# A change to a kernel

A Trainium2 kernel in Tile for eight cores. Each change is traced through the code before it is run; then its result is given, and at the end why.

## The inputs

From the reference program:

~~~python
D_MODEL = 1024
BATCH = 1
SEQ = 1024
DEPTH = 2
GRID_W = 64
CTX_LEN = 256
EPS = 1e-6
ROPE_BASE = 10000.0
CONV_CH = 256
CONV_K = 31
RET_HEADS = 4
RET_DK = 64
RET_DV = 64
RET_CHUNK = 64
MLA_HEADS = 8
MLA_Q_RANK = 256
MLA_KV_RANK = 128
MLA_NOPE = 64
MLA_ROPE = 32
MLA_V = 64
D_MIX = CONV_CH + RET_HEADS * RET_DV + MLA_HEADS * MLA_V
PROJ_SIZES = (2 * CONV_CH, RET_HEADS * RET_DK, RET_HEADS * RET_DK, RET_HEADS * RET_DV, RET_HEADS * RET_DV,
              MLA_Q_RANK, MLA_KV_RANK, MLA_ROPE)
D_IN = 2 * CONV_CH + 2 * RET_HEADS * RET_DK + 2 * RET_HEADS * RET_DV + MLA_Q_RANK + MLA_KV_RANK + MLA_ROPE
D_FF = ((8 * D_MODEL // 3 + 255) // 256) * 256
ATTN_BLOCK = 128
kernel_name = "hybrid_conv_retention_mla_dit_block"
_drawn_inputs = setup_float32
def setup_float32(seed: int = 0) -> dict:
    key = jax.random.key(0)
    ks = iter(jax.random.split(key, 32))
    L = DEPTH
    def nrm(shape, scale):
        return jax.random.normal(next(ks), shape, jnp.float32) * scale
    def gain(n):
        return 1.0 + nrm((L, n), 0.02)
    base = jnp.log1p(-jnp.power(2.0, -5.0 - jnp.arange(RET_HEADS, dtype=jnp.float32)))
    return {
        "x": nrm((BATCH, SEQ, D_MODEL), 1.0),
        "c": nrm((BATCH, D_MODEL), 1.0),
        "ctx": nrm((BATCH, CTX_LEN, D_MODEL), 1.0),
        "c_ctx": nrm((D_MODEL,), 1.0),
        "mod_w": nrm((L, D_MODEL, 6 * D_MODEL), 0.5 * D_MODEL ** -0.5),
        "mod_b": nrm((L, 6 * D_MODEL), 0.02),
        "pre1_g": gain(D_MODEL),
        "post1_g": gain(D_MODEL),
        "pre2_g": gain(D_MODEL),
        "post2_g": gain(D_MODEL),
        "w_in": nrm((L, D_MODEL, D_IN), D_MODEL ** -0.5),
        "conv_w": nrm((L, CONV_K, CONV_CH), CONV_K ** -0.5),
        "conv_b": nrm((L, CONV_CH), 0.02),
        "conv_ln_g": gain(CONV_CH),
        "conv_ln_b": nrm((L, CONV_CH), 0.02),
        "ret_log_decay": base[None, None, :] * jnp.exp(nrm((L, 2, RET_HEADS), 0.1)),
        "ret_gn_g": gain(RET_HEADS * RET_DV),
        "mla_q_norm_g": gain(MLA_Q_RANK),
        "mla_w_uq": nrm((L, MLA_Q_RANK, MLA_HEADS * (MLA_NOPE + MLA_ROPE)), MLA_Q_RANK ** -0.5),
        "mla_kv_norm_g": gain(MLA_KV_RANK),
        "mla_w_ukv": nrm((L, MLA_KV_RANK, MLA_HEADS * (MLA_NOPE + MLA_V)), MLA_KV_RANK ** -0.5),
        "w_out": nrm((L, D_MIX, D_MODEL), D_MIX ** -0.5),
        "ffn_w_in": nrm((L, D_MODEL, 2 * D_FF), D_MODEL ** -0.5),
        "ffn_w_out": nrm((L, D_FF, D_MODEL), D_FF ** -0.5),
    }
def setup_float32(seed=0):
    import zlib
    import numpy as np
    out = dict(_drawn_inputs(seed))
    spreads = {}
    factors = {'pre1_g': 4.381,
     'post1_g': 6.546,
     'pre2_g': 5.027,
     'post2_g': 6.865,
     'conv_b': 5.706,
     'conv_ln_g': 35.566,
     'conv_ln_b': 36.165,
     'ret_gn_g': 8.0,
     'mla_q_norm_g': 8.0,
     'mla_kv_norm_g': 8.0}
    for name, (base, spread) in spreads.items():
        noise = np.random.default_rng([zlib.crc32(name.encode()), seed]).standard_normal(out[name].shape)
        drawn = base * np.exp(spread * noise) if base else spread * noise
        out[name] = __import__('jax').numpy.asarray(drawn.astype(out[name].dtype))
    for name, factor in factors.items():
        out[name] = (out[name] * factor).astype(out[name].dtype)
    return out
def setup_inputs():
    return {k: jnp.asarray(v).astype(jnp.bfloat16) for k, v in setup_float32(0).items()}
~~~

## The kernel

This version passes the check below. Parts that the changes do not touch are left out, as marked.

~~~python
import numpy as np
import concourse.bass as bass
import concourse.tile as tile
from concourse import mybir
F32 = mybir.dt.float32
F16 = mybir.dt.float16
BF = mybir.dt.bfloat16
ALU = mybir.AluOpType
ACT = mybir.ActivationFunctionType
AX = mybir.AxisListType
PSUM = bass.MemoryType.PSUM
RG = [list(range(8))]
EIGHT = ("core_a", "core_b", "hbm")
D = 1024
NT = 160
NL = 128
FF = 2816
EPS = 1e-6
MW = 8 * 128 + 2 * NT
SHW = 5 * 128 + 2 * NT + 3
def input_shard_spec():
    return {
        "x": (None, EIGHT, None),
        "ctx": (None, EIGHT, None),
        "c": (None, EIGHT),
        "c_ctx": (EIGHT,),
        "mod_w": (None, EIGHT, None),
    }
def _tables():
    per_core = []
    for r in range(8):
# ... lines 32 to 34 left out
        def rope_tab(width, parts):
            f = width // 4
            inv = 10000.0 ** (-np.arange(f) / f)
            cs, sn = np.ones((128, NT)), np.zeros((128, NT))
            for p in range(128):
                d = p % width
                pos = row if d < width // 2 else col
                ang = pos * inv[d % f]
# ... lines 43 to 59 left out
        cols += [np.broadcast_to(np.concatenate(v)[None], (128, 24)) for v in (df, db, mf, mb)]
        per_core.append(np.concatenate([np.broadcast_to(c, (128, c.shape[1])) for c in cols], axis=1))
# ... lines 62 to 77 left out
    shared = np.concatenate([ident, rot(64), rot(32), np.maximum(t - s, 0), np.maximum(s - t, 0),
                             np.broadcast_to(tl + 1, (128, NT)), np.broadcast_to(tr, (128, NT)),
                             127 - s, s, 31 - s], axis=1).astype(np.float16)
    return core, shared
def kernel(tc, ins, outs):
    nc = tc.nc
    V, S, G, T, Q = nc.vector, nc.scalar, nc.gpsimd, nc.tensor, nc.sync
# ... lines 85 to 92 left out
    with es:
        P = lambda name, bufs=1, **k: es.enter_context(tc.tile_pool(name=name, bufs=bufs, **k))
        cst = P("cst")
        ring = P("ring", 12)
        wk = P("wk", 2)
# ... lines 98 to 101 left out
        def mmt(name="mm"):
            return ps.tile([128, 512], F32, tag="mm", name=name)
        def stt_(name="st"):
            return pst.tile([128, 512], F32, tag="st", name=name)
        def acct(name="acc"):
            return pacc.tile([128, 512], F32, tag="acc", name=name)
        SYNC = mybir.DependencyInfo(mybir.DependencyClass.Sync, mybir.DependencyReason.DATA)
        def after(dma, gate):
            if gate is not None:
                tc.add_manual_dep(dma.ins, gate.ins.name, SYNC, reason="load after the exchange")
        def chunk(src, nk, n, gate=None, w=None):
            if w is None:
                w = ring.tile([128, 2048], BF, tag="w", name="w")
            wv = w[:, 0:nk * n].rearrange("p (k n) -> p k n", k=nk)
            after(Q.dma_start(wv, src.rearrange("(k p) n -> p k n", p=128)), gate)
# ... lines 117 to 134 stand in the diff
        dplus, dminus = sh[:, 384:512], sh[:, 512:640]
        tokf, tokb = sh[:, 640:800], sh[:, 800:960]
        scol = sh[:, 960:963]
        warm = cst.tile([128, 2], F32, name="warm")
        V.memset(warm[:], 0.0)
        S.activation(warm[:], warm[:], ACT.Tanh)
        PNAMES = (("pre1_g", 8), ("post1_g", 8), ("pre2_g", 8), ("post2_g", 8), ("conv_b", 2), ("conv_ln_g", 2),
                  ("conv_ln_b", 2), ("ret_gn_g", 2), ("mla_q_norm_g", 2), ("mla_kv_norm_g", 1))
        pa0 = cst.tile([64, 128], BF, name="pa0")
        Q.dma_start(pa0[0:48, :], ins["mod_b"][0, :].rearrange("(b p) -> b p", p=128))
        Q.dma_start(pa0[48:64, :], ins["pre1_g"][:, :].rearrange("l (b p) -> (l b) p", p=128))
        pa = cst.tile([70, 128], BF, name="pa")
        pb = cst.tile([48, 128], BF, name="pb")
        pc = cst.tile([124, 128], BF, name="pc")
        lgb = cst.tile([128, 16], BF, name="lgb")
        off = {"pre1_g": (0, 8)}
        def load_params():
            row = 0
            for n, nb in PNAMES[1:]:
                Q.dma_start(pa[row:row + 2 * nb, :], ins[n][:, :].rearrange("l (b p) -> (l b) p", p=128))
                off[n] = (16 + row, nb)
                row += 2 * nb
        ct = cst.tile([128, FC], F16, name="ct")
        RC, RS = ct[:, 0:160], ct[:, 160:320]
        MC, MS = ct[:, 320:480], ct[:, 480:640]
        hm = ct[:, 640:656]
        cdist = ct[:, 656:704].rearrange("p (d n) -> p d n", d=2)
        cmask = ct[:, 704:752].rearrange("p (d n) -> p d n", d=2)
        identb = cst.tile([128, 128], BF, name="identb")
        V.tensor_copy(identb[:], ident)
# ... lines 165 to 171 stand in the diff
        V.memset(mhalf[:], -0.5)
        PK = cst.tile([128, 1088], F16, name="PK")
        PVS = cst.tile([128, 1040], F16, name="PVS")
        PV = PVS[:, 0:528].rearrange("p (h e) -> p h e", h=8)
        GS = PVS[:, 528:1040].rearrange("p (s d b e) -> p s d b e", s=2, d=2, b=2)
        junk = cst.tile([1, 4], F16, name="junk")
        KEc = cst.tile([128, 4, 256], F16, name="KEc")
        KOc = cst.tile([128, 4, 256], F16, name="KOc")
# ... lines 180 to 184 left out
        for ke, ko in ((PKE, PKO), (KEc, KOc)):
            G.memset(ke[96:128, :, :], 1.0)
            G.memset(ko[0:32, :, :], 0.0)
            G.memset(ko[0:1, :, :], 1.0)
        G.memset(QO[0:32, :, :], 0.0)
        G.memset(PV[:, :, 64:66], 1.0)
        G.memset(VVc[:, :, :, 64:66], 1.0)
        onesm = cst.tile([128, 128], F16, name="onesm")
        V.memset(onesm[:], 1.0 / 256)
        sc = cst.tile([128, 2], F32, name="sc")
        S.activation(sc[:], c2[:], ACT.Tanh, scale=0.5)
        sc1 = cst.tile([128, 2], F32, name="sc1")
        V.scalar_tensor_tensor(sc1[:], sc[:], 1.0, c2[:], ALU.add, ALU.mult)
        scv = cst.tile([128, 2], F16, name="scv")
        V.tensor_scalar(scv[:], sc1[:], 0.5, None, ALU.mult)
        MOD = cst.tile([128, 2, 48, 2], F32, name="MOD")
        def mod_part(l, g, dst):
# ... lines 202 to 216 stand in the diff
            T.transpose(tp[:, 128 * b:128 * (b + 1)], xin[:, 128 * b:128 * (b + 1)], identb[:])
        for b in range(0, 8, 2):
# ... lines 219 to 225 stand in the diff
        CW = cst.tile([128, 124], F32, name="CW")
        def tr_to(dst, src, n):
            t = ps.tile([128, 1024], BF, tag="mm", name="tp")
            T.transpose(t[:, 0:n], src[0:n, :], identb[0:n, 0:n])
            V.tensor_copy(dst, t[:, 0:n])
        t = ps.tile([128, 1024], BF, tag="mm", name="tp")
        T.transpose(t[:, 0:64], pa0[:, :], identb[0:64, 0:64])
        V.tensor_copy(MB[:, 0:48], t[:, 0:48])
        V.tensor_copy(PT[:, 0:16], t[:, 48:64])
# ... lines 235 to 241 stand in the diff
        def scaled(n, l, f, name):
            o = cst.tile([128, off[n][1]], F32, name=name)
            V.tensor_scalar(o[:], par(n, l), f, None, ALU.mult)
            return o
        def coef_a(l, gname, blk, name):
            o = cst.tile([128, 8, 2], F32, name=name)
            V.tensor_scalar(o[:], MOD[:, l, blk:blk + 8, :], 1.0, None, ALU.add)
            V.tensor_tensor(o[:], o[:], par(gname, l).unsqueeze(2).broadcast_to([128, 8, 2]), ALU.mult)
            return o
        def coef_g(l, gname, blk, name):
            o = cst.tile([128, 8, 2], F32, name=name)
            V.tensor_tensor(o[:], MOD[:, l, blk:blk + 8, :], par(gname, l).unsqueeze(2).broadcast_to([128, 8, 2]), ALU.mult)
# ... lines 254 to 256 left out
        def load_uqkv(l):
            wq_ = ring.tile([128, 2048], BF, tag="w", name="w")
            wq = wq_[:, 0:1536].rearrange("p (k n) -> p k n", k=2)
            Q.dma_start(wq, ins["mla_w_uq"][l].rearrange("(k p) n -> p k n", p=128))
            wkv_ = ring.tile([128, 2048], BF, tag="w", name="w")
            wkv = wkv_[:, 0:1024].rearrange("p (h e) -> p h e", h=8)
            Q.dma_start(wkv, ins["mla_w_ukv"][l].rearrange("p (h e) -> p h e", h=8))
            return wq, wkv
        def arrange(wq, wkv, krc):
            krw = wk.tile([128, 8, 4, 32], BF, tag="krw", name="krw", bufs=1)
            V.tensor_copy(krw[:], krc[:, :, 128:160].unsqueeze(2).broadcast_to([128, 8, 4, 32]))
            wk2 = wk.tile([128, 8, 64], BF, tag="wk2", name="wk2", bufs=1)
            wq2 = wk.tile([128, 2, 768], BF, tag="wuq2", name="wuq2", bufs=1)
# ... lines 270 to 277 left out
        def load_win(l, gate=None):
            out = {}
            for i, (a, b) in enumerate(win_order):
                if a < 0:
                    out[a] = load_uqkv(l)
                else:
                    out[a] = chunk(ins["w_in"][l, :, a:b], 8, b - a, gate=gate if i == 1 else None)
                if i == 0 and l == 0:
                    Q.dma_start(ct[:], core_tab[bass.ds(pid, 1), :, :].rearrange("o p f -> (o p) f"))
                    Q.dma_start(lgb[:], ins["ret_log_decay"][:, :, :].rearrange("l d h -> (l d h)").rearrange("(o n) -> o n", o=1).broadcast_to([128, 16]))
                    Q.dma_start(pc[:], ins["conv_w"][:, :, :].rearrange("l k (b p) -> (l k b) p", p=128))
                    load_params()
                    Q.dma_start(pb[:], ins["mod_b"][1, :].rearrange("(b p) -> b p", p=128))
            return out
        mp1 = cst.tile([128, 160], F32, name="mp1")
        mg1 = wk.tile([128, 8, 160], F32, tag="yp", name="mg1", bufs=1)
        def load_rest(gate):
            for i, (l, g) in enumerate(((0, 1), (0, 2), (1, 0), (1, 1), (1, 2))):
                load_mod(l, g, gate if i == 0 else None)
        def mod_send():
            for i, (l, g) in enumerate(((0, 1), (0, 2), (1, 0), (1, 1), (1, 2))):
                mod_part(l, g, mp1[:, 32 * i:32 * (i + 1)])
            gather(mg1[:], mp1[:])
        def mod_recv():
            V.reduce_sum(MOD[:, 0, 16:48, :], mg1[:, :, 0:64].rearrange("p r (b v) -> p b v r", v=2), axis=AX.X)
            V.reduce_sum(MOD[:, 1, :, :], mg1[:, :, 64:160].rearrange("p r (b v) -> p b v r", v=2), axis=AX.X)
            V.tensor_tensor(MOD[:, 0, 16:48, :], MOD[:, 0, 16:48, :], MB[:, 16:48].unsqueeze(2).broadcast_to([128, 32, 2]), ALU.add)
            V.tensor_tensor(MOD[:, 1, :, :], MOD[:, 1, :, :], MB[:, 48:96].unsqueeze(2).broadcast_to([128, 48, 2]), ALU.add)
        def build_decay(l):
            Mk = wk.tile([128, 4, 128], F16, tag="Mk", name="Mk", bufs=1)
            for h in range(4):
                e = wk.tile([128, 128], F32, tag="mke", name="mke")
                V.tensor_scalar(e[:], dminus, lg[:, l * 8 + 4 + h:l * 8 + 5 + h], None, ALU.mult)
                V.scalar_tensor_tensor(e[:], dplus, lg[:, l * 8 + h:l * 8 + h + 1], e[:], ALU.mult, ALU.add)
# ... lines 312 to 314 left out
            for d in range(2):
                for b in range(2):
                    S.activation(XI[:, d, b, :], (tokf, tokb)[d], ACT.Exp, scale=lgp[:, l, d, b:b + 1])
                    cv = co[:, :, :, d, b].rearrange("p n c -> p (n c)")
                    S.activation(cv, cdist[:, d, :], ACT.Exp, scale=lgp[:, l, d, b:b + 1])
                    V.tensor_tensor(cv, cv, cmask[:, d, :], ALU.mult)
            ze = wk.tile([128, 4, 4], F32, tag="ze", name="ze", bufs=1)
            for i, (d, c) in enumerate(((0, 0), (1, 1), (0, 2), (1, 1))):
                np_ = 128 if i < 2 else 32
                S.activation(ze[0:np_, i, :], lg[0:np_, l * 8 + 4 * d:l * 8 + 4 * d + 4], ACT.Exp, scale=scol32[0:np_, c:c + 1])
            return Mk, XI, co, ze
        def build_diag(l, mid=None):
            dg = one.tile([128, 31, 2, 128], F16, tag="dg", name="dg")
            for k in range(31):
                for b in range(2):
                    i = (l * 31 + k) * 2 + b
                    e = V if (2 * k + b) % (3 - l) == 0 else G
# ... lines 332 to 335 left out
        def sums(acc, sq, b, nb, width, n):
            T.matmul(acc[:, 0:1], sq[:, 0:128], inv[n][:], start=(b == 0), stop=(b == nb - 1 and width == 128))
            if width > 128:
                T.matmul(acc[:, 1:2], sq[:, 32:160], inv[n][:], start=False, stop=(b == nb - 1))
        def rstd(acc, width, name, eps=EPS):
            ne = 2 if width > 128 else 1
            v = wk.tile([128, 2], F32, tag="rv", name=name)
            V.tensor_scalar(v[:, 0:ne], acc[:, 0:ne], eps, None, ALU.add)
            r = wk.tile([128, 2], F32, tag="rr", name=name)
            G.tensor_tensor(r[:, 0:ne], v[:, 0:ne], mhalf[:, 0:ne], ALU.pow)
            dgr = wk.tile([128, NT], F16, tag="dgr", name=name)
            V.tensor_scalar(dgr[:, 0:128], ident, r[:, 0:1], None, ALU.mult)
            if width > 128:
                V.tensor_scalar(dgr[:, 128:160], ident[:, 96:128], r[:, 1:2], None, ALU.mult)
            bt = stt_()
# ... lines 351 to 364 stand in the diff
            V.tensor_tensor(t[:, 0:width], xT[:, b, 0:width], r[:, 0:width], ALU.mult)
            for v, (c0, c1) in enumerate(SEG):
                if c1 > width:
                    continue
                if on_v:
# ... lines 370 to 381 stand in the diff
                T.matmul(out, w[:, k, c0:c0 + m], h[:, k, 0:width], start=(k == 0), stop=(k == 7))
        def gemm_k(groups, h, width):
            for k in range(8):
                for outs_ in groups:
# ... lines 386 to 405 stand in the diff
            if width > 128:
                V.tensor_scalar(dgr[:, 128:160], ident[:, 96:128], r[:, 1:2], None, ALU.mult)
            bt = stt_()
            T.matmul(bt[:, 0:width], ones[:], dgr[:, 0:width], start=True, stop=True)
            return bt
        def residual_mod(yp, acc, width, eps, A, l, shblk):
            ne = 2 if width > 128 else 1
            v = wk.tile([128, 2], F32, tag="rv", name="ry")
# ... lines 414 to 429 stand in the diff
                e.tensor_tensor(yp[:, b, 0:width], yp[:, b, 0:width], rr[:, 0:width], ALU.mult)
                e.tensor_tensor(xT[:, b, 0:width], xT[:, b, 0:width], yp[:, b, 0:width], ALU.add)
            for b in (0, 1):
                upd(V, rb, b)
            rx = spread(r2, width, "rx")
            h = wk.tile([128, 8, NT], F16, tag="h", name="h", bufs=1)
            for b in range(8):
                if b in (3, 5, 7):
                    upd(G, rs, b)
                elif b > 1:
                    upd(V, rb, b)
                apply_mod(h, b, rx, A, l, shblk, width, b in (3, 7))
            return h
        win = load_win(0, mgate)
        wprep = arrange(*win[-1], win[1792])
        h = modulated(A1[0], 0, 0, NT)
        hops = dict(lastop)
        def behind_h():
            st = contextlib.ExitStack()
            st.enter_context(tc.issue_after(hops["V"].ins))
            st.enter_context(tc.issue_after(hops["S"].ins))
# ... lines 451 to 453 left out
        G.memset(sL[:], 0.0)
        G.memset(sC[:], 0.0)
# ... lines 456 to 468 left out
        for l in range(2):
# ... lines 470 to 485 left out
            two = lambda q: q[:, 0:320].rearrange("p (b t) -> p b t", b=2)
            t, tcq_ = mmt(), mmt()
            tv, tcq = two(t), two(tcq_)
            for k in range(8):
                for out, w_, c0, wd, i in ((tv[:, 0], w, 0, NT, 0), (tv[:, 1], krwv, 0, NT, 1), (tcq[:, 0, 0:W], win[1536], 0, W, 0), (tcq[:, 1, 0:W], win[1536], 128, W, 1)):
                    T.matmul(out, w_[:, k, c0:c0 + 128], h[:, k, 0:wd], start=(k == 0 and i == 0), stop=(k == 7 and i == 1))
            sq = wk.tile([128, NT], BF, tag="sq", name="sq", bufs=3)
            S.activation(sq[:], tv[:, 0], ACT.Square)
            acc = acct()
            sums(acc, sq, 0, 1, NT, 128)
            accq = acct()
            for b in range(2):
                sq = wk.tile([128, NT], BF, tag="sq", name="sq", bufs=3)
                S.activation(sq[:, 0:W], tcq[:, b, 0:W], ACT.Square)
                sums(accq, sq, b, 2, W, 256)
# ... lines 501 to 505 left out
            r = rstd(acc, NT, "rckv")
            rq_ = rstd(accq, W, "rcq")
# ... lines 508 to 512 left out
            S.copy(krr[:], tv[:, 1])
            t3 = acct()
            T.matmul(t3[:, 0:NT], rot32, krr[:], start=True, stop=True)
            ckf = wk.tile([128, NT], F32, tag="ckf", name="ckf", bufs=1)
            V.tensor_scalar(ckf[:], tv[:, 0], kvg[:, 0:1], None, ALU.mult)
            ckn = wk.tile([128, NT], F16, tag="ckn", name="ckn", bufs=1)
            V.tensor_tensor(ckn[:], ckf[:], r[:, 0:NT], ALU.mult)
            V.tensor_tensor(cqn[:, :, 0:W], cqf[:, :, 0:W], rq_[:, 0:W].unsqueeze(1).broadcast_to([128, 2, W]), ALU.mult)
            tau, tag_ = mmt(), mmt()
            tuv, tgv = two(tau), two(tag_)
# ... lines 523 to 525 left out
            S.activation(th[:, :, 0:W], tgv[:, :, 0:W], ACT.Tanh, scale=0.5)
            YP = wk.tile([128, 2, 220], F16, tag="YP", name="YP", bufs=1)
            V.scalar_tensor_tensor(YP[:, :, 15:143], th[:, :, 0:128], 1.0, tuv[:, :, 0:128], ALU.add, ALU.mult)
            ev = GE[:].rearrange("p (s g b t) -> p s g b t", s=2, g=2, b=2)
            if not last:
                V.scalar_tensor_tensor(YP[:, :, 173:205], th[:, :, 128:160], 1.0, tuv[:, :, 128:160], ALU.add, ALU.mult)
# ... lines 532 to 538 left out
            t4 = acct()
            for j in range(4):
                T.matmul(t4[:, 128 * j:128 * j + 128], wk2[:, 2 * j:2 * j + 2, :], ckn[:, 0:128], start=True, stop=True)
            t5 = acct()
# ... lines 543 to 548 left out
            V.tensor_tensor(kro[:], ta[:], tb[:], ALU.add)
            V.tensor_copy(PKE[64:96], kro[64:96, 0:128].unsqueeze(1).broadcast_to([32, 4, 128]))
            V.tensor_copy(PKO[32:64], kro[32:64, 0:128].unsqueeze(1).broadcast_to([32, 4, 128]))
# ... lines 552 to 559 left out
            if l == 0:
                with behind_h():
                    V.tensor_copy(hm32[:], hm)
                for i in range(16):
                    G.tensor_scalar(HL[:, i, :], ident, hm32[:, i:i + 1], 1.0, ALU.mult, ALU.mult)
            S.copy(PV[:, :, 0:64], t5[:].rearrange("p (h e) -> p h e", h=8))
            scl = 96.0 ** -0.5
            for half in range(2):
                t = mmt()
                tv = t[:, 0:320].rearrange("p (b t) -> p b t", b=2)
                for i in range(2):
                    j = 2 * half + i
                    for k in range(2):
                        T.matmul(tv[:, i, 0:W], wuq[:, k, 128 * j:128 * j + 128], cqn[:, k, 0:W], start=(k == 0), stop=(k == 1))
                S.activation(QE[0:64, 2 * half:2 * half + 2, 0:W], tv[0:64, :, 0:W], ACT.Copy, scale=scl)
                S.activation(QO[64:128, 2 * half:2 * half + 2, 0:W], tv[64:128, :, 0:W], ACT.Copy, scale=scl)
            t = mmt()
            tv = t[:, 0:320].rearrange("p (b t) -> p b t", b=2)
            for i in range(2):
                for k in range(2):
                    T.matmul(tv[:, i, 0:W], wuq[:, k, 512 + 128 * i:640 + 128 * i], cqn[:, k, 0:W], start=(k == 0), stop=(k == 1))
            raw = wk.tile([128, 2, NT], F16, tag="raw", name="raw", bufs=1)
            S.activation(raw[:, :, 0:W], tv[:, :, 0:W], ACT.Copy, scale=scl)
            t = mmt()
            tv = t[:, 0:320].rearrange("p (b t) -> p b t", b=2)
            T.matmul(tv[:, :, 0:W], rot32, raw[:, :, 0:W], start=True, stop=True)
            ra = wk.tile([128, 2, NT], F16, tag="ra", name="ra", bufs=1)
            V.tensor_tensor(ra[:, :, 0:W], raw[:, :, 0:W], MC[:, 0:W].unsqueeze(1).broadcast_to([128, 2, W]), ALU.mult)
            rb = wk.tile([128, 2, NT], F16, tag="rb", name="rb", bufs=1)
            V.tensor_tensor(rb[:, :, 0:W], tv[:, :, 0:W], MS[:, 0:W].unsqueeze(1).broadcast_to([128, 2, W]), ALU.mult)
            rq = wk.tile([128, 2, NT], F16, tag="rq", name="rq", bufs=1)
            V.tensor_tensor(rq[:, :, 0:W], ra[:, :, 0:W], rb[:, :, 0:W], ALU.add)
# ... lines 592 to 595 left out
            def rope64(src, dst, scale, width):
                raw = wk.tile([128, 2, NT], F16, tag="raw", name="raw", bufs=1)
                S.activation(raw[:, :, 0:width], src, ACT.Copy, scale=scale)
                tr = mmt()
# ... lines 600 to 602 left out
                V.tensor_tensor(a[:, :, 0:width], raw[:, :, 0:width], RC[:, 0:width].unsqueeze(1).broadcast_to([128, 2, width]), ALU.mult)
                b = wk.tile([128, 2, NT], F16, tag="rb", name="rb", bufs=1)
                V.tensor_tensor(b[:, :, 0:width], trv[:, :, 0:width], RS[:, 0:width].unsqueeze(1).broadcast_to([128, 2, width]), ALU.mult)
                V.tensor_tensor(dst, a[:, :, 0:width], b[:, :, 0:width], ALU.add)
            tkk, tvv = mmt(), mmt()
            tkv, tvw = two(tkk), two(tvv)
# ... lines 609 to 618 left out
            tt = ps.tile([128, 1024], F16, tag="mm", name="tp")
# ... lines 620 to 629 left out
            for d in range(2):
                V.tensor_tensor(kz[:, d, :].rearrange("p (h e) -> p h e", h=4), tt[:, 256:512].rearrange("p (h e) -> p h e", h=4),
                                ze[:, d, :].unsqueeze(2).broadcast_to([128, 4, 64]), ALU.mult)
                V.tensor_tensor(kzc[:, d, :].rearrange("p (h e) -> p h e", h=4), tt[0:32, 768:1024].rearrange("p (h e) -> p h e", h=4),
                                ze[0:32, 2 + d, :].unsqueeze(2).broadcast_to([32, 4, 64]), ALU.mult)
            for src, (kk, v_) in enumerate(((kz, vt), (kzc, vc))):
                t = mmt()
# ... lines 637 to 645 left out
            def gate_x3():
                gates.append(G.tensor_copy(junk[0:1, 0:1], RVS[0:1, 7, 0:1]))
# ... lines 648 to 653 left out
            mix = wk.tile([128, 8, NT], F16, tag="mix", name="mix", bufs=1)
            if l == 0:
                load_rest(sgate)
            wout = [chunk(ins["w_out"][l, :, 256 * i:256 * (i + 1)], 8, 256, gate=sgate if l == 1 and i == 0 else None) for i in range(4)]
            prod = []
            for n in range(2 if last else 3):
                pr = wk.tile([128, 8, 4, 64], F16, tag="pr", name="pr", bufs=3)
                src = 0 if n == 0 else 1
                G.tensor_tensor(pr[:], RVS[:, :, 528 + 256 * src:784 + 256 * src].rearrange("p c (q e) -> p c q e", q=4),
                                     co[:, n].rearrange("p c d b -> p c (d b)").unsqueeze(3).broadcast_to([128, 8, 4, 64]), ALU.mult)
# ... lines 664 to 669 left out
            def halo():
                t = mmt()
# ... lines 672 to 732 left out
            def probs_a(par_, j):
                Kc, QT, kr0, row0, kr1, o0 = SIDE[par_]
                Pt = wk.tile([128, MW], F16, tag="Pt", name="Pt")
                pv = Pt[:, 1024:1344].rearrange("p (b t) -> p b t", b=2)
                t = stt_()
                tv = t[:, 0:320].rearrange("p (b t) -> p b t", b=2)
# ... lines 739 to 750 left out
            def mix_v(par_, j, Pt, pv):
# ... lines 752 to 755 left out
                if not last:
                    av = accc[32 * par_:32 * par_ + 32, 0:264].rearrange("p (j e) -> p j e", j=4)
                    for kb in (8, 9):
                        T.matmul(av[:, j, 0:65], pv[:, kb - 8, 128:160], VVc[:, kb - 8, hh, 0:65], start=(kb == 8 and j == 0), stop=(kb == 9 and j == 3), tile_position=(0, 32 * par_))
                for kb in range(8):
                    T.matmul(accv[:, j, 0:65], Pt[:, 128 * kb:128 * kb + 128], RVS[:, kb, 66 * hh:66 * hh + 65], start=False, stop=(kb == 7 and j == 3))
            def finish(a, np0, np_, dst, par_):
# ... lines 763 to 765 left out
                V.tensor_tensor(dst, accv[:, :, 0:64], rc[np0:np0 + np_].broadcast_to([np_, 4, 64]), ALU.mult)
            max_head(0, 0, (0, 1))
            ctx_k(0)
            V.tensor_copy(KEc[64:96].rearrange("p j (r t) -> p j r t", r=8), RK[64:96, :, 1056:1088].unsqueeze(1).broadcast_to([32, 4, 8, 32]))
            ctx_k(1)
            V.tensor_copy(KOc[32:64].rearrange("p j (r t) -> p j r t", r=8), RK[32:64, :, 1056:1088].unsqueeze(1).broadcast_to([32, 4, 8, 32]))
            halo()
            max_head(0, 1, (0, 1))
            tq_ = mmt()
            tqv = two(tq_)
# ... lines 776 to 791 left out
            V.tensor_tensor(a_[:, :, 0:W], qraw[:, :, 0:W], RC[:, 0:W].unsqueeze(1).broadcast_to([128, 2, W]), ALU.mult)
            trq = mmt()
            trv = two(trq)
            T.matmul(trv[:, :, 0:W], rot64, qraw[:, :, 0:W], start=True, stop=True)
            b_ = wk.tile([128, 2, NT], F16, tag="rb", name="rb", bufs=1)
            V.tensor_tensor(b_[:, :, 0:W], trv[:, :, 0:W], RS[:, 0:W].unsqueeze(1).broadcast_to([128, 2, W]), ALU.mult)
# ... lines 798 to 800 left out
            def gate_gemm():
                gt_.append(two(mmt()))
                for b in range(2):
                    gemm8(gt_[0][:, b, 0:W], win[1280], 128 * b, 128, h, W)
            def gate_act():
                S.activation(thg[:, :, 0:W], gt_[0][:, :, 0:W], ACT.Tanh, scale=0.5)
                V.scalar_tensor_tensor(sg[:, :, 0:W], thg[:, :, 0:W], 1.0, gt_[0][:, :, 0:W], ALU.add, ALU.mult)
            def q_rot():
                V.tensor_tensor(qT[:, :, 0:W], a_[:, :, 0:W], b_[:, :, 0:W], ALU.add)
                for d in range(2):
                    V.tensor_tensor(qx[:, d, :, 0:W], qT[:, :, 0:W], XI[:, d, :, 0:W], ALU.mult)
            def ret_scores():
                Sr = wk.tile([128, 4, 128], F16, tag="Sr", name="Sr", bufs=1)
                for i in range(2):
                    t = mmt()
# ... lines 816 to 819 left out
                if not last:
                    Src = wk.tile([32, 4, 32], F16, tag="Src", name="Src", bufs=1)
                    for i in range(2):
                        t = mmt()
# ... lines 824 to 830 left out
            def conv_some(n):
                if not conv_t:
                    conv_t.append(mmt())
                cv = two(conv_t[0])
# ... lines 835 to 840 left out
            def conv_bias():
                cv = two(conv_t[0])
                for b in range(2):
                    V.tensor_scalar(cd[:, b, 0:W], cv[:, b, 0:W], par("conv_b", l)[:, b:b + 1], None, ALU.add)
                    G.tensor_copy(cdh[:, b, 0:W], cd[:, b, 0:W])
            def conv_mean():
                acc = mmt()
                for b in range(2):
                    T.matmul(acc[:, 0:W], onesm[:], cdh[:, b, 0:W], start=(b == 0), stop=(b == 1))
                sqs = []
                for b in range(2):
                    V.tensor_tensor(cd[:, b, 0:W], cd[:, b, 0:W], acc[:, 0:W], ALU.subtract)
                    sq = wk.tile([128, NT], BF, tag="sq", name="sq", bufs=3)
                    S.activation(sq[:, 0:W], cd[:, b, 0:W], ACT.Square)
                    sqs.append(sq)
                return sqs
            def conv_z(b, r):
# ... lines 858 to 860 left out
                S.activation(th[:, 0:W], zt[:, 0:W], ACT.Tanh, scale=0.5, bias=lnb05[:, b:b + 1])
                return zt, th
            def conv_fin(b, zz):
                zt, th = zz
                V.tensor_scalar(zt[:, 0:W], zt[:, 0:W], 0.5, lnb05[:, b:b + 1], ALU.mult, ALU.add)
                V.scalar_tensor_tensor(mix[:, b, 0:W], th[:, 0:W], 1.0, zt[:, 0:W], ALU.add, ALU.mult)
            def state(idx, dst):
                t = mmt()
                n_ = 0
                for i in idx:
                    for c in range(8):
                        T.matmul(t[:, 0:256], ident, prod[i][:, c].rearrange("p q e -> p (q e)"), start=(n_ == 0), stop=(n_ == 8 * len(idx) - 1))
                        n_ += 1
                tq = t[:, 0:256].rearrange("p (d b e) -> p d b e", d=2, b=2)
                V.tensor_copy(dst[0:64, :, :, 0, :], tq[0:64])
                V.tensor_copy(dst[64:128, :, :, 1, :], tq[64:128])
            def ret_out(o_, np_, Ss, v_, c0, st_):
# ... lines 878 to 883 left out
                for n_, (o1, l1, r1) in enumerate(ops):
                    T.matmul(o1, l1, r1, start=(n_ == 0), stop=(n_ == 7))
            def gn_a(a, np_):
                av = a[0:np_, 0:256].rearrange("p (h e) -> p h e", h=4)
                mu = wk.tile([128, 4, 1], F32, tag="mu", name="mu")
                V.reduce_sum(mu[0:np_], av, axis=AX.X)
                V.tensor_scalar(mu[0:np_], mu[0:np_], 1.0 / 64, None, ALU.mult)
                d = wk.tile([128, 4, 64], F32, tag="gd", name="gd")
                V.tensor_tensor(d[0:np_], av, mu[0:np_].broadcast_to([np_, 4, 64]), ALU.subtract)
                d2 = wk.tile([128, 4, 64], F32, tag="gd2", name="gd2")
                S.activation(d2[0:np_], d[0:np_], ACT.Square)
                return d, d2
            def gn_b(d, d2, np_):
                vr = wk.tile([128, 4, 1], F32, tag="vr", name="vr")
                V.reduce_sum(vr[0:np_], d2[0:np_], axis=AX.X)
                V.tensor_scalar(vr[0:np_], vr[0:np_], 1.0 / 64, EPS, ALU.mult, ALU.add)
                vq = wk.tile([128, 4, 1], F32, tag="vq", name="vq")
                G.tensor_tensor(vq[0:np_], vr[0:np_], mhalf[0:np_, :].unsqueeze(2), ALU.pow)
                return vq
            def gn_c(d, vr, np_):
                yr = wk.tile([128, 4, 64], F16, tag="yr", name="yr")
                V.tensor_tensor(yr[0:np_], d[0:np_], vr[0:np_].broadcast_to([np_, 4, 64]), ALU.mult)
# ... lines 906 to 913 left out
            for i, (par_, js) in enumerate(steps):
                for n, j in enumerate(js):
# ... lines 916 to 933 left out
                    Pt, pv = probs_a(par_, j)
# ... lines 935 to 940 left out
                    if i == 3 and n == 1:
                        ro = acct("ro")
                        ret_out(ro[:, 0:256], 128, Sr, vt, 0, sL)
                        g0 = gn_a(ro, 128)
                        if not last:
                            roc = mmt("roc")
# ... lines 947 to 955 left out
                    probs_b(par_, j, Pt, 1)
                    pend = (par_, j, Pt, pv)
                    if i == 3 and n == 0:
                        cacc = mmt()
                        for b in range(2):
                            sums(cacc, sqs[b], b, 2, W, 256)
                        if l == 0:
                            mod_recv()
                    if i == 3 and n == 1:
                        r = rstd(cacc, W, "rln")
# ... lines 966 to 984 left out
            tt = ps.tile([128, 1024], F16, tag="mm", name="tp")
            ttv = tt[:, 0:640].rearrange("p (b t) -> p b t", b=4)
            for b in range(4):
                T.transpose(ttv[:, b, 0:128], att[:, 2 * b:2 * b + 2, :].rearrange("p h e -> p (h e)"), ident)
                if not last:
                    for p_ in range(2):
                        T.transpose(ttv[64 * p_:64 * p_ + 64, b, 128:160], attc[32 * p_:32 * p_ + 32, b, :], ident[32 * p_:32 * p_ + 32, 32 * p_:32 * p_ + 32], tile_position=(32 * p_, 64 * p_))
            S.copy(mix[:, 4:8, 0:W], ttv[:, :, 0:W])
            conv_fin(1, zts[1])
            tt = ps.tile([128, 1024], F16, tag="mm", name="tp")
# ... lines 995 to 999 left out
            for b in range(2):
                V.scalar_tensor_tensor(mix[:, 2 + b, 0:W], ttv[:, b, 0:W], gn05[:, b:b + 1], sg[:, b, 0:W], ALU.mult, ALU.mult)
            if l == 0:
                GP1 = {0: coef_g(0, "post1_g", 16, "GP1_0")}
            mla.close()
            if l == 0:
                GP1[1] = coef_g(1, "post1_g", 16, "GP1_1")
                A2 = {0: coef_a(0, "pre2_g", 32, "A2_0"), 1: coef_a(1, "pre2_g", 32, "A2_1")}
                GP2 = {0: coef_g(0, "post2_g", 40, "GP2_0"), 1: coef_g(1, "post2_g", 40, "GP2_1")}
                A1[1] = coef_a(1, "pre1_g", 8, "A1_1")
# ... lines 1010 to 1023 stand in the diff
            spare = []
            def load_ahead():
                if last:
                    spare.append(one.tile([128, 3, 2048], BF, tag="dg", name="sp1"))
                    t_ = one.tile([128, 4, 2048], BF, tag="RVS", name="sp2")
                    for n in range(7):
                        d_ = spare[0][:, n] if n < 3 else t_[:, n - 3]
                        ahead.append(chunk(ins["ffn_w_out"][1, 256 * n:256 * (n + 1), :], 2, 1024, w=d_))
                else:
                    t_ = one.tile([128, 4, 2048], BF, tag="RVS", name="sp2")
                    for n, (k0, k1, i) in enumerate(((0, 8, 0), (8, 16, 0), (16, 22, 0), (0, 8, 1))):
                        ahead.append(chunk(ins["ffn_w_out"][0, 128 * k0:128 * k1, 256 * i:256 * (i + 1)], k1 - k0, 256, w=t_[:, n]))
            for c in range(11):
                if c == (4 if last else 3):
                    load_ahead()
                wu = chunk(ins["ffn_w_in"][l, :, 256 * c:256 * (c + 1)], 8, 256)
                wg = chunk(ins["ffn_w_in"][l, :, FF + 256 * c:FF + 256 * (c + 1)], 8, 256)
                for m in range(2):
                    t = mmt()
                    tv = t[:, 0:320].rearrange("p (b t) -> p b t", b=2)
                    gemm8(tv[:, 1, 0:W], wg, 128 * m, 128, h, W)
                    gemm8(tv[:, 0, 0:W], wu, 128 * m, 128, h, W)
                    s_ = wk.tile([128, NT], F32, tag="silu", name="silu", bufs=3)
                    fS = S.activation(s_[:, 0:W], tv[:, 1, 0:W], ACT.Tanh, scale=0.5)
                    s2 = wk.tile([128, NT], F32, tag="silu2", name="silu2", bufs=3)
                    V.scalar_tensor_tensor(s2[:, 0:W], s_[:, 0:W], 1.0, tv[:, 1, 0:W], ALU.add, ALU.mult)
                    fV = V.tensor_tensor(hid[:, 2 * c + m, 0:W], tv[:, 0, 0:W], s2[:, 0:W], ALU.mult)
# ... lines 1051 to 1058 left out
            yp = wk.tile([128, 8, NT], F32, tag="yp", name="yp", bufs=1)
            acc = acct()
            for i in range(4):
                ws = [ahead.pop(0) if ahead else chunk(ins["ffn_w_out"][l, 128 * k0:128 * k1, 256 * i:256 * (i + 1)], k1 - k0, 256) for k0, k1 in ((0, 8), (8, 16), (16, 22))]
                for m in range(2):
                    t = mmt()
                    for k in range(22):
                        T.matmul(t[:, 0:W], ws[k // 8][:, k % 8, 128 * m:128 * m + 128], hid[:, k, 0:W], start=(k == 0), stop=(k == 21))
                    post(t[:, 0:W], 2 * i + m, GP2[l], yp, acc, W)
            win = load_win(1)
            h = residual_mod(yp, acc, W, 4 * EPS, A1[1], 1, 0)
        GD = wk.tile([128, 8, 128], F16, tag="Pt", name="GD")
# ... lines 1071 to 1073 left out
        GPb = wk.tile([128, 1024], F32, tag="yp", name="GPb", bufs=1)
        identf = cst.tile([128, 128], F32, name="identf")
        V.tensor_copy(identf[:], ident)
        for hf in range(2):
            t = acct()
            for i in range(4):
                T.transpose(t[:, 128 * i:128 * i + 128], xT[:, 4 * hf + i, 0:128], identf[:])
            S.copy(xtok[:, 512 * hf:512 * hf + 512], t[:])
            t = acct()
            T.matmul(t[:], ones[:], GD[:, 4 * hf:4 * hf + 4, :], start=True, stop=True)
            S.copy(GPb[:, 512 * hf:512 * hf + 512], t[:])
        yt = [mmt(), mmt()]
        for c in range(11):
            w = ahead.pop(0) if ahead else chunk(ins["ffn_w_out"][1, 256 * c:256 * (c + 1), :], 2, 1024)
# ... lines 1088 to 1092 left out
        fo = wk.tile([128, 1024], BF, tag="Pt", name="fo")
        for hf in range(2):
            scr = wk.tile([128, 512], BF, tag="cqf", name="scr", bufs=1)
            S.activation(scr[:], yt[hf][:], ACT.Square, accum_out=ss[:, hf:hf + 1])
        sv = wk.tile([128, 2], F32, tag="rv", name="sv")
        V.tensor_tensor(sv[:, 0:1], ss[:, 0:1], ss[:, 1:2], ALU.add)
        V.tensor_scalar(sv[:, 0:1], sv[:, 0:1], 1.0 / D, 4 * EPS, ALU.mult, ALU.add)
        sr = wk.tile([128, 2], F32, tag="rr", name="sr")
        G.tensor_tensor(sr[:, 0:1], sv[:, 0:1], mhalf[:, 0:1], ALU.pow)
        for hf in range(2):
# ... lines 1103 to 1105 left out
            (V if hf else G).tensor_tensor(fo[:, cs], o_[:], xtok[:, cs], ALU.add)
        fas = [one.tile([128, 8, 512], BF, tag=("RK", "RVS")[hf], name=f"fa{hf}") for hf in range(2)]
# ... lines 1108 to 1112 left out
        for hf, cs in enumerate(halves):
            fa = fas[hf]
            Q.dma_start(outs[0][0].rearrange("(r p) n -> p r n", p=128)[:, :, cs], fa[:])
~~~

## The check

Each version is built for the chip and then run in the instruction-level simulator with its race detector on. The run must end, and the outputs must be finite and agree with the reference within bounds. A version can fail by a data race, a semaphore race, a deadlock, NaN or inf, wrong values, a read of memory that it has not written, or a refusal by the build. The simulator fills memory that was never written with NaN and refuses most reads of bytes that still belong to an earlier tile. Tile gives a tile its slot at its first write; tiles of one tag take their slots in the order in which the code first writes them, while other ready work may be reordered; a deadlock over slots is found when the kernel is built. The race detector takes semaphore waits and drains, with what follows from them, as order. Queue order serves between TensorE's matmuls and transposes, except in the row-tile case below; on another engine it does not order a compute instruction's write after an earlier compute instruction's read, whatever the distance. It also counts as data races, when nothing orders them, two engines on one PSUM bank and 32-partition quadrant, reads included; two matmuls from different row tiles of one tiling mode into one bank and quadrant; and two Pool instructions in which different Q7 cores both read or both write the same 16 partitions, the cores being counted from each operand's start partition. A wait on an engine's compute instruction covers its earlier compute instructions. Most reads of SBUF or PSUM bytes last written under another tensor's name are refused, padding included.

## Change 1, to the kernel above

~~~diff
--- before.py
+++ after.py
@@ -117,18 +117,18 @@
             return wv
         es.enter_context(tc.manual_schedule(engines={ET.Pool, ET.SP}))
         c2 = cst.tile([128, 2], BF, name="c2")
-        Q.dma_start(c2[:, 0:1], ins["c"][0, :].rearrange("(p o) -> p o", o=1))
-        Q.dma_start(c2[:, 1:2], ins["c_ctx"][:].rearrange("(p o) -> p o", o=1))
         mw = {}
         def load_mod(l, g, gate=None):
             w = ring.tile([128, 2048], BF, tag="w", name="w")
             after(Q.dma_start(w[:], ins["mod_w"][l, :, 2048 * g:2048 * (g + 1)]), gate)
             mw[l, g] = w
+        load_mod(0, 0)
+        Q.dma_start(c2[:, 0:1], ins["c"][0, :].rearrange("(p o) -> p o", o=1))
+        Q.dma_start(c2[:, 1:2], ins["c_ctx"][:].rearrange("(p o) -> p o", o=1))
         xin = wk.tile([128, 1024], BF, tag="Pt", name="xin")
         Q.dma_start(xin[:], ins["x"][0])
-        cin = wk.tile([32, 1024], BF, tag="Pt", name="cin")
-        Q.dma_start(cin[:], ins["ctx"][0])
-        load_mod(0, 0)
+        cin = wk.tile([128, 1024], BF, tag="Pt", name="cin")
+        Q.dma_start(cin[96:128, :], ins["ctx"][0])
         sh = cst.tile([128, SHW], F16, name="sh")
         S.dma_start(sh[:], shared_tab[:, :])
         ident, rot64, rot32 = sh[:, 0:128], sh[:, 128:256], sh[:, 256:384]
@@ -165,7 +165,7 @@
         ones = cst.tile([128, 128], F16, name="ones")
         V.memset(ones[:], 1.0)
         inv = {}
-        for n_ in (1024, 128, 256):
+        for n_ in (1024, 512, 128, 256):
             inv[n_] = cst.tile([128, 1], BF, name=f"inv{n_}")
             V.memset(inv[n_][:], 1.0 / n_)
         mhalf = cst.tile([128, 4], F32, name="mhalf")
@@ -202,15 +202,21 @@
             t = mmt()
             for b in range(16):
                 T.matmul(t[:, 2 * b:2 * b + 2], mw[l, g][:, 128 * b:128 * (b + 1)], scv[:], start=True, stop=True)
-            V.tensor_copy(dst, t[:, 0:32])
+            return V.tensor_copy(dst, t[:, 0:32])
         def gather(dst, src):
             with tc.collective(replica_groups=RG, shared_outs=[dst], sems=1) as cc:
                 inc = cc.remote_dma_broadcast_einops(dst, src, remote_sem=cc.sems[0], repeat="R p f -> S p R f")
                 cc.wait_inc(cc.sems[0], inc, acquire=[dst])
         mp0 = cst.tile([128, 32], F32, name="mp0")
         mg0 = cst.tile([128, 8, 32], F32, name="mg0")
-        mod_part(0, 0, mp0[:])
+        mgate = mod_part(0, 0, mp0[:])
         gather(mg0[:], mp0[:])
+        MX2 = cst.tile([128, 2], F32, name="MX2")
+        V.memset(MX2[:], 1.0)
+        junk2 = wk.tile([128, 1024], BF, tag="yp", name="junk2", bufs=1)
+        S.activation(junk2[:], xin[:], ACT.Square, accum_out=MX2[:, 0:1])
+        S.activation(junk2[96:128, :], cin[96:128, :], ACT.Square, accum_out=MX2[96:128, 1:2])
+        V.tensor_scalar(MX2[:], MX2[:], 1.0 / D, None, ALU.mult)
         xT = one.tile([128, 8, NT], F32, name="xT")
         tp = ps.tile([128, 1024], BF, tag="mm", name="tp")
         for b in range(8):
@@ -219,7 +225,7 @@
             V.tensor_copy(xT[:, b:b + 2, 0:128], tp[:, 128 * b:128 * b + 256].rearrange("p (b t) -> p b t", b=2))
         tp = ps.tile([128, 1024], BF, tag="mm", name="tp")
         for b in range(8):
-            T.transpose(tp[:, 32 * b:32 * (b + 1)], cin[:, 128 * b:128 * (b + 1)], identb[0:32, 0:32])
+            T.transpose(tp[:, 32 * b:32 * (b + 1)], cin[96:128, 128 * b:128 * (b + 1)], identb[96:128, 96:128], tile_position=(96, 0))
         V.tensor_copy(xT[:, :, 128:160], tp[:, 0:256].rearrange("p (b t) -> p b t", b=8))
         PT = cst.tile([128, 86], F32, name="PT")
         MB = cst.tile([128, 96], F32, name="MB")
@@ -235,7 +241,7 @@
         def par(n, l):
             r0, nb = off[n]
             return PT[:, r0 + l * nb:r0 + (l + 1) * nb]
-        mgate = V.reduce_sum(MOD[:, 0, 0:16, :], mg0[:].rearrange("p r (b v) -> p b v r", v=2), axis=AX.X)
+        V.reduce_sum(MOD[:, 0, 0:16, :], mg0[:].rearrange("p r (b v) -> p b v r", v=2), axis=AX.X)
         V.tensor_tensor(MOD[:, 0, 0:16, :], MOD[:, 0, 0:16, :], MB[:, 0:16].unsqueeze(2).broadcast_to([128, 16, 2]), ALU.add)
         lgp = cst.tile([128, 2, 2, 2], F32, name="lgp")
         lg = cst.tile([128, 16], F32, name="lg")
@@ -351,14 +357,6 @@
             T.matmul(bt[:, 0:width], ones[:], dgr[:, 0:width], start=True, stop=True)
             return bt
         SEG = ((0, 128), (128, 160))
-        def sumsq_x(width):
-            acc = acct()
-            for b in range(8):
-                sq = wk.tile([128, NT], BF, tag="sq", name="sq", bufs=3)
-                S.activation(sq[:, 0:width], xT[:, b, 0:width], ACT.Square)
-                sums(acc, sq, b, 8, width, 1024)
-            V.tensor_copy(MX2[:], acc[:, 0:2])
-            return rstd(acc, width, "rx")
         lastop = {}
         def apply_mod(h, b, r, A, l, shblk, width, on_v):
             t = wk.tile([128, NT], F16, tag="ht", name="ht", bufs=3)
@@ -370,12 +368,20 @@
                     lastop["V"] = V.tensor_scalar(h[:, b, c0:c1], t[:, c0:c1], A[:, b, v:v + 1], MOD[:, l, shblk + b, v:v + 1], ALU.mult, ALU.add)
                 else:
                     lastop["S"] = S.activation(h[:, b, c0:c1], t[:, c0:c1], ACT.Identity, scale=A[:, b, v:v + 1], bias=MOD[:, l, shblk + b, v:v + 1])
-        MX2 = cst.tile([128, 2], F32, name="MX2")
         def modulated(A, l, shblk, width):
-            r = sumsq_x(width)
+            r = rstd(MX2, width, "rx")
             h = wk.tile([128, 8, NT], F16, tag="h", name="h", bufs=1)
+            hc = wk.tile([128, 8, 32], F32, tag="gd", name="hc")
+            V.tensor_tensor(hc[:], xT[:, :, 128:160], r[:, 128:160].unsqueeze(1).broadcast_to([128, 8, 32]), ALU.mult)
+            G.tensor_tensor(hc[:], hc[:], A[:, :, 1:2].broadcast_to([128, 8, 32]), ALU.mult)
+            G.tensor_tensor(h[:, :, 128:160], hc[:], MOD[:, l, shblk:shblk + 8, 1:2].broadcast_to([128, 8, 32]), ALU.add)
             for b in range(8):
-                apply_mod(h, b, r, A, l, shblk, width, b % 2)
+                t = wk.tile([128, NT], F16, tag="ht", name="ht", bufs=3)
+                V.tensor_tensor(t[:, 0:128], xT[:, b, 0:128], r[:, 0:128], ALU.mult)
+                if b in (2, 4, 6):
+                    lastop["V"] = V.tensor_scalar(h[:, b, 0:128], t[:, 0:128], A[:, b, 0:1], MOD[:, l, shblk + b, 0:1], ALU.mult, ALU.add)
+                else:
+                    lastop["S"] = S.activation(h[:, b, 0:128], t[:, 0:128], ACT.Identity, scale=A[:, b, 0:1], bias=MOD[:, l, shblk + b, 0:1])
             return h
         def gemm8(out, w, c0, m, h, width):
             for k in range(8):
@@ -386,20 +392,21 @@
                     for i, (out, w, c0) in enumerate(outs_):
                         T.matmul(out, w[:, k, c0:c0 + 128], h[:, k, 0:width], start=(k == 0 and i == 0), stop=(k == 7 and i == len(outs_) - 1))
         def post(psum_blk, b, GP, yp, acc, width):
-            sq = wk.tile([128, NT], BF, tag="sq", name="sq", bufs=3)
-            S.activation(sq[:, 0:width], psum_blk, ACT.Square)
             for v, (c0, c1) in enumerate(SEG):
                 if c1 > width:
                     continue
                 V.tensor_scalar(yp[:, b, c0:c1], psum_blk[:, c0:c1], GP[:, b, v:v + 1], None, ALU.mult)
+            sq = wk.tile([128, NT], BF, tag="sq", name="sq", bufs=3)
+            S.activation(sq[:, 0:width], psum_blk, ACT.Square)
             xy = wk.tile([128, NT], BF, tag="xy", name="xy")
-            G.tensor_tensor(xy[:, 0:width], xT[:, b, 0:width], yp[:, b, 0:width], ALU.mult)
+            (V if b > 5 else G).tensor_tensor(xy[:, 0:width], xT[:, b, 0:width], yp[:, b, 0:width], ALU.mult)
             pp = wk.tile([128, NT], BF, tag="pp", name="pp")
             S.activation(pp[:, 0:width], yp[:, b, 0:width], ACT.Square)
             for i, q in enumerate((sq, xy, pp)):
-                T.matmul(acc[:, 2 * i:2 * i + 1], q[:, 0:128], inv[1024][:], start=(b == 0 and i == 0), stop=(b == 7 and i == 2 and width == 128))
+                ic = inv[512 if i == 1 else 1024]
+                T.matmul(acc[:, 2 * i:2 * i + 1], q[:, 0:128], ic[:], start=(b == 0 and i == 0), stop=(b == 7 and i == 2 and width == 128))
                 if width > 128:
-                    T.matmul(acc[:, 2 * i + 1:2 * i + 2], q[:, 32:160], inv[1024][:], start=False, stop=(b == 7 and i == 2))
+                    T.matmul(acc[:, 2 * i + 1:2 * i + 2], q[:, 32:160], ic[:], start=False, stop=(b == 7 and i == 2))
         def spread(r, width, name):
             dgr = wk.tile([128, NT], F16, tag="dgr", name=name)
             V.tensor_scalar(dgr[:, 0:128], ident, r[:, 0:1], None, ALU.mult)
@@ -414,16 +421,18 @@
             V.tensor_scalar(v[:, 0:ne], acc[:, 0:ne], eps, None, ALU.add)
             r = wk.tile([128, 2], F32, tag="rr", name="ry")
             G.tensor_tensor(r[:, 0:ne], v[:, 0:ne], mhalf[:, 0:ne], ALU.pow)
-            a = wk.tile([128, 2], F32, tag="ra1", name="ra1")
-            V.tensor_tensor(a[:, 0:ne], acc[:, 4:4 + ne], r[:, 0:ne], ALU.mult)
-            V.scalar_tensor_tensor(a[:, 0:ne], acc[:, 2:2 + ne], 2.0, a[:, 0:ne], ALU.mult, ALU.add)
-            rb = spread(r, width, "ry")
-            V.tensor_tensor(a[:, 0:ne], a[:, 0:ne], r[:, 0:ne], ALU.mult)
-            V.tensor_tensor(MX2[:, 0:ne], MX2[:, 0:ne], a[:, 0:ne], ALU.add)
+            st3 = wk.tile([128, 4], F32, tag="ra1", name="ra1")
+            V.tensor_copy(st3[:], acc[:, 2:6])
+            a = wk.tile([128, 2], F32, tag="ra2", name="ra2")
+            for c in range(ne):
+                V.scalar_tensor_tensor(a[:, c:c + 1], st3[:, 2 + c:3 + c], r[:, c:c + 1], st3[:, c:c + 1], ALU.mult, ALU.add)
+            for c in range(ne):
+                V.scalar_tensor_tensor(MX2[:, c:c + 1], a[:, c:c + 1], r[:, c:c + 1], MX2[:, c:c + 1], ALU.mult, ALU.add)
             v2 = wk.tile([128, 2], F32, tag="rv2", name="rv2")
             V.tensor_scalar(v2[:, 0:ne], MX2[:, 0:ne], 0.0, EPS, ALU.max, ALU.add)
             r2 = wk.tile([128, 2], F32, tag="rr2", name="rr2")
             G.tensor_tensor(r2[:, 0:ne], v2[:, 0:ne], mhalf[:, 0:ne], ALU.pow)
+            rb = spread(r, width, "ry")
             rs = wk.tile([128, NT], F32, tag="rs", name="rs", bufs=1)
             S.copy(rs[:, 0:width], rb[:, 0:width])
             def upd(e, rr, b):
@@ -1010,14 +1019,13 @@
             yp = wk.tile([128, 8, NT], F32, tag="yp", name="yp", bufs=1)
             acc = acct()
             for i in range(4):
-                t = mmt()
-                tv = two(t)
+                tm = [mmt(), mmt()]
                 for k0 in (0, 4):
                     for m in range(2):
                         for k in range(k0, k0 + 4):
-                            T.matmul(tv[:, m, 0:W], wout[i][:, k, 128 * m:128 * m + 128], mix[:, k, 0:W], start=(k == 0 and m == 0), stop=(k == 7 and m == 1))
+                            T.matmul(tm[m][:, 0:W], wout[i][:, k, 128 * m:128 * m + 128], mix[:, k, 0:W], start=(k == 0), stop=(k == 7))
                 for m in range(2):
-                    post(tv[:, m, 0:W], 2 * i + m, GP1[l], yp, acc, W)
+                    post(tm[m][:, 0:W], 2 * i + m, GP1[l], yp, acc, W)
             h = residual_mod(yp, acc, W, EPS, A2[l], l, 24)
             hid = one.tile([128, 22, NT], F16, tag="RK", name="hid")
             ahead = []
~~~

### Trace

Step 1. Hunks in order.
- Loads: `load_mod(0, 0)` moves ahead of the `c`, `c_ctx`, `xin` and `cin` loads on SP. `cin` (tag "Pt") becomes [128,1024], filled at partitions 96 to 127.
- `inv` gains key 512.
- `mod_part` returns its copy, and `mgate` is now that copy. New code: `MX2`, `junk2` (tag "yp"), two ScalarE squares with `accum_out`, and a scaling.
- The `cin` transposes use partitions 96:128 and `tile_position=(96, 0)`.
- The MOD `reduce_sum` is no longer the gate.
- `sumsq_x` goes.
- `modulated` takes statistics from `MX2`. The context columns go through `hc` (tag "gd") on VectorE and Pool.
- `post`: the square moves below the scaling, `xy` is on VectorE for b 6 and 7, and xy is weighted by 1/512.
- `residual_mod`: `st3` copies `acc[:, 2:6]`, new fused updates of `MX2`, and `spread` comes later.
- The w_out projection: two "mm" tiles per i instead of one.

Step 2. SP order and the gate. `after` makes the second w_in load of layer 0 wait for `mgate`. That copy needs `mw[0,0]` and `scv`, which need only the `mod_w` and `c2` loads, and those precede the gated load on SP. Could a cycle form? No: nothing before `mgate` needs a later SP load. `lastop["V"] = V.tensor_scalar(...)` with `hops["V"].ins` shows that VectorE calls return an object with `.ins`, so the new return value serves.

Step 3. `cin`. Tag "Pt" in `wk` has two buffers: `xin` is written first, `cin` second. Both are 2048 bytes per partition, as `cin` was before. Only rows 96:128 are written; are rows 0:96 ever read? The transposes read `cin[96:128, ...]`, the square reads `cin[96:128, :]`. No other printed line reads it.

Step 4. The transposes. Each has K=32 at partitions 96 to 127, identity `identb[96:128, 96:128]`, a 32x32 identity because the diagonal block is taken. Output is `tp[:, 32b:32b+32]`, 128 partitions. Row tile 96 agrees with the operand's start, as the Trainium skill asks in its TensorE page. Could two row tiles meet in one bank? All eight use row tile 96, and this `tp` is a separate tile from the one for x.

Step 5. `MX2` layout. The old column 1 came from `sq[:, 32:160]`, so partition p held token 32+p, and partitions 96 to 127 held tokens 128 to 159. The new `accum_out=MX2[96:128, 1:2]` puts context token i at partition 96+i: the same. Partitions 0 to 95 of column 1 hold 1/1024 after the memset and scaling, finite. `dgr[:, 128:160]` is `ident[:, 96:128]` times `r[:, 1:2]`, zero in those rows, so they add nothing. Every byte that `rstd` reads of `MX2` is written.

Step 6. `junk2` in tag "yp", one buffer: 2048 bytes inside the 5120 of `mg1`. Its last access is the second square. `mg1` is first written by the later gather, as a shared output of a collective, and then `yp` follows. First writes keep code order, and `junk2` depends only on `xin` and `cin`, so the slot is freed.

Step 7. `modulated`. `r` is a PSUM tile of 160 columns. `hc = xT[:, :, 128:160] * r` takes one PSUM input on VectorE, which is legal. Pool then reads `hc`, `A` and `MOD`, all SBUF. `hc` is 8*32*4 = 1024 bytes, equal to "gd" [128,4,64] F32. Both of these Pool instructions start everything at partition 0, so in them the same cores touch the same partitions. Block b=0 goes to ScalarE, b=6 sets `lastop["V"]`, b=7 sets `lastop["S"]`: both keys exist for `behind_h`. Columns 0:128 and 128:160 of `h` together cover all that NT-wide matmuls read.

Step 8. Arithmetic of the residual. `acc` columns 2, 3 now hold 2*mean(x*y), since 1/512 is exact in bf16; columns 4, 5 hold mean(y*y). `a = pp*r + 2xy`, then `MX2 += a*r`, which gives 2xy*r + pp*r*r. That equals the removed sequence, where the factor 2.0 was in the instruction.

Step 9. The projection. `tm = [mmt(), mmt()]` gives m=0 and m=1 a bank each, with start at k=0 and stop at k=7 per tile. For k0=0 then 4 the groups interleave but sit in different tiles. `yt = [mmt(), mmt()]` shows that two "mm" tiles live at once already. Closed.

Step 10. `V.tensor_copy(st3[:], acc[:, 2:6])` reads four PSUM columns whatever the width. Which columns does `post` write? With width 160: `acc[:, 2i:2i+1]` gives columns 0, 2, 4, and `acc[:, 2i+1:2i+2]` under `if width > 128` gives 1, 3, 5. All six are written in layer 0, so both calls there are sound.

Step 11. Is `residual_mod` ever called with width 128? W's definition is left out, but printed lines fix it. In the last layer `ttv[:, b, 128:160]` is written only under `if not last`, and `S.copy(mix[:, 4:8, 0:W], ttv[:, :, 0:W])` reads 0:W; likewise the context accumulators are skipped. The passing kernel can read only written columns, so W is 128 when `last`. In the loop over l, `h = residual_mod(yp, acc, W, EPS, A2[l], l, 24)` has no condition printed, and the last layer's ffn_w_in GEMMs need that `h`. So the call at l=1 has width 128 and `ne` = 1.

Step 12. Layer 1 by hand. `acc = acct()` is a fresh tile. For b=0: i=0 writes column 0 with start, i=1 column 2, i=2 column 4; b=3 adds onto the same three; b=7 ends with stop at column 4. Columns 1, 3, 5 get nothing. Could the start flag count as a write? The Trainium skill's PSUM page says it clears has_written bits over the bank, not data; the other bytes keep their old contents. `st3[:]` then reads columns 2, 3, 4, 5, of which 3 and 5 hold either fill or an earlier tile's bytes of tag "acc". The removed code read `acc[:, 4:4 + ne]` and `acc[:, 2:2 + ne]`, that is columns 4 and 2 only.

Step 13. Does it matter that `st3` columns 1 and 3 are never used when `ne` is 1? The updates loop `for c in range(ne)` over columns 0 and 2 of `st3`, so values would be right. The copy is still a read of PSUM bytes that this tile never had written, and the check refuses most reads of bytes last written under another tensor's name.

Step 14. Weighing. Loads, row tile, statistics layout, Pool operands and the algebra all close. One fault stands: the fixed-width read `acc[:, 2:6]` in layer 1, after layer 0 has gone through cleanly. It lies on every schedule, since no ordering produces writes to columns 3 and 5. The forecast is a refused read of unwritten or stale PSUM at the second layer's first `residual_mod`.

Verdict before the run: it reads memory that it has not written, or goes out of bounds (chance of passing: 7 in 100).

### Result

The version read memory that it had not written, or went out of bounds.

~~~text
concourse.bass_interp.WorkerFailure: Worker process crashed during simulation: 1 (exit code 1), 2 (exit code 1), 3 (exit code 1), 4 (exit code 1), 5 (exit code 1), 6 (exit code 1), 7 (exit code 1), 8 (exit code 1)
Worker 1 raised RuntimeError: Attempt to read data for psum tensor acc_3813 (id: 253) accessed memory that's potentially conflicting with
- av0_3244 (line 107, id: 181)
(The other workers' errors are in this exception's `raised`, and on stderr.)
~~~

## Trying a fix

Steps 10 to 13 found this fault: `V.tensor_copy(st3[:], acc[:, 2:6])` at width 128 also reads columns 3 and 5 of `acc_3813`, which `post` left unwritten; their bytes still belong to `av0_3244`. The repair copies only columns that `post` wrote, two when `ne` is 1.

~~~diff
--- before.py
+++ after.py
@@ -423,5 +423,9 @@
             G.tensor_tensor(r[:, 0:ne], v[:, 0:ne], mhalf[:, 0:ne], ALU.pow)
             st3 = wk.tile([128, 4], F32, tag="ra1", name="ra1")
-            V.tensor_copy(st3[:], acc[:, 2:6])
+            if ne == 2:
+                V.tensor_copy(st3[:], acc[:, 2:6])
+            else:
+                for c in (0, 2):
+                    V.tensor_copy(st3[:, c:c + 1], acc[:, 2 + c:3 + c])
             a = wk.tile([128, 2], F32, tag="ra2", name="ra2")
             for c in range(ne):
~~~

At width 128 the patch reads `acc` columns 2 and 4 only, both written by `post`, and fills `st3` columns 0 and 2, the two that the loop over `range(ne)` reads. Width 160 is unchanged. The extra copy adds one small VectorE instruction and no tile. What remains is a second fault hidden in layer 1 or in the final part; the simulation had already gone through layer 0, so that risk is modest. Chance of passing: 88 in 100.

The patched version passed the check.

The pass confirms that the fixed-width copy at width 128 was the fault and that nothing behind it fails the check; the patched version was not run on a chip. The patch cures it: columns 3 and 5 are no longer read. It adds no order and keeps the whole change, at the price of one more VectorE copy for `ne` 1. Two copies bounded by `ne`, from `acc[:, 2:2 + ne]` and `acc[:, 4:4 + ne]`, would serve as well.

## Why change 1 failed

The deciding rule is the check's: most reads of bytes last written under another tensor's name are refused, this copy's among them, whether or not the values are used later.

The removed code read `acc[:, 4:4 + ne]` and `acc[:, 2:2 + ne]`, so its reads narrowed with the width; that is what protected it.

On a chip (not run) only the checker would object: `for c in range(ne)` never uses `st3` columns 1 and 3, so the stale values reach no result.

The trace in hindsight. The forecast was right. Step 12 decided it, by running `post` at width 128 and setting columns 2 to 5 of the read against the three columns written; step 13 rightly noted that the extra values go unused.

Step 11 rested on left-out lines for W, inferred from the `if not last` branches; the result bears it out, since the patch changes the reads only for `ne` 1 and the patched version passes.

Step 6 is false in "`junk2` depends only on `xin` and `cin`, so the slot is freed" as far as dependence goes: its squares also write `MX2` through `accum_out`, after `V.memset(MX2[:], 1.0)`. That memset waits on nothing later, so the slot is still freed. Step 7 is inexact in "`r` is a PSUM tile of 160 columns": `stt_()` gives a [128, 512] tile of which 160 columns are written, and the reads of `r` stay inside those.

The message settles step 12's open choice between fill and an earlier tile's bytes: it was an earlier tile.

To carry over. When several reads of a PSUM accumulator, each bounded by a width-dependent count, are merged into one fixed-range copy, list the columns the matmuls write at every width the function is called with, including the last layer's narrower one.
